# A change to a kernel

A Trainium2 kernel in Tile for eight cores. Each change is traced through the code before it is run; then its result is given, and at the end why.

## The inputs

From the reference program:

~~~python
D_MODEL = 1024
BATCH = 1
SEQ = 256
DEPTH = 2
CHUNK = 64
HEAD_DIM = 64
BLOCK_Q = 128
EPS = 1e-6
A_HEADS = 8
A_KV_HEADS = 2
WINDOW = 128
WINDOW_CHUNKS = WINDOW // CHUNK
B_HEADS = 8
C_HEADS = 8
N_BRANCHES = 3
A_Q = A_HEADS * HEAD_DIM
A_KV = A_KV_HEADS * HEAD_DIM
B_W = B_HEADS * HEAD_DIM
C_W = C_HEADS * HEAD_DIM
IN_SIZES = (A_Q, A_KV, A_KV, B_W, B_W, B_W, B_HEADS, C_W, C_W, C_W, N_BRANCHES * D_MODEL)
IN_COLS = sum(IN_SIZES)
FORGET_OFF = A_Q + 2 * A_KV + 3 * B_W
PEER_HEADS = 8
PEER_NKEYS = 128
PEER_EXPERTS = PEER_NKEYS * PEER_NKEYS
PEER_DKEY = 128
PEER_TOPK = 16
PEER_BLOCK = 128
ADA_PARTS = 6
kernel_name = "chunk_causal_hybrid_gated_mixers_peer"
_drawn_inputs = setup_float32
def setup_float32(seed: int = 0) -> dict:
    key = jax.random.key(0)
    ks = jax.random.split(key, 24)
    f32 = jnp.float32
    D, L = D_MODEL, DEPTH
    def nrm(k, shape, scale):
        return jax.random.normal(k, shape, f32) * scale
    col_scale = jnp.ones((IN_COLS,), f32).at[FORGET_OFF:FORGET_OFF + B_HEADS].set(0.1)
    return {
        'x': nrm(ks[0], (BATCH, SEQ, D), 1.0),
        'c': nrm(ks[1], (BATCH, D), 1.0),
        'w_ada': nrm(ks[2], (L, D, ADA_PARTS * D), 0.5 * D ** -0.5),
        'b_ada': nrm(ks[3], (L, ADA_PARTS * D), 0.02),
        'norm1_g': 1.0 + nrm(ks[4], (L, D), 0.02),
        'w_in': nrm(ks[5], (L, D, IN_COLS), D ** -0.5) * col_scale,
        'b_gate': nrm(ks[6], (L, N_BRANCHES, D), 0.02),
        'q_norm_a': 1.0 + nrm(ks[7], (L, HEAD_DIM), 0.02),
        'k_norm_a': 1.0 + nrm(ks[8], (L, HEAD_DIM), 0.02),
        'sinks': nrm(ks[9], (L, A_HEADS), 0.5),
        'q_norm_b': 1.0 + nrm(ks[10], (L, HEAD_DIM), 0.02),
        'k_norm_b': 1.0 + nrm(ks[11], (L, HEAD_DIM), 0.02),
        'b_forget': 2.0 + 4.0 * jax.random.uniform(ks[12], (L, B_HEADS), f32),
        'w_out_a': nrm(ks[13], (L, A_Q, D), A_Q ** -0.5),
        'w_out_b': nrm(ks[14], (L, B_W, D), B_W ** -0.5),
        'w_out_c': nrm(ks[15], (L, C_W, D), C_W ** -0.5),
        'w_out': nrm(ks[16], (L, D, D), D ** -0.5),
        'norm2_g': 1.0 + nrm(ks[17], (L, D), 0.02),
        'w_query': nrm(ks[18], (L, D, PEER_HEADS * PEER_DKEY), D ** -0.5),
        'q_norm_peer': 1.0 + nrm(ks[19], (L, PEER_DKEY), 0.02),
        'sub_keys_1': nrm(ks[20], (L, PEER_HEADS, PEER_NKEYS, PEER_DKEY // 2), (PEER_DKEY // 2) ** -0.5),
        'sub_keys_2': nrm(ks[21], (L, PEER_HEADS, PEER_NKEYS, PEER_DKEY // 2), (PEER_DKEY // 2) ** -0.5),
        'expert_u': nrm(ks[22], (L, PEER_EXPERTS, D), D ** -0.5),
        'expert_v': nrm(ks[23], (L, PEER_EXPERTS, D), 0.5),
    }
def setup_float32(seed=0):
    import zlib
    import numpy as np
    out = dict(_drawn_inputs(seed))
    spreads = {}
    factors = {'norm1_g': 5.408,
     'b_gate': 8.0,
     'q_norm_a': 8.0,
     'k_norm_a': 8.0,
     'sinks': 7.264,
     'q_norm_b': 8.0,
     'k_norm_b': 8.0,
     'norm2_g': 3.197,
     'q_norm_peer': 3.22}
    for name, (base, spread) in spreads.items():
        noise = np.random.default_rng([zlib.crc32(name.encode()), seed]).standard_normal(out[name].shape)
        drawn = base * np.exp(spread * noise) if base else spread * noise
        out[name] = jnp.asarray(drawn.astype(out[name].dtype))
    for name, factor in factors.items():
        out[name] = (out[name] * factor).astype(out[name].dtype)
    return out
def setup_inputs():
    return {k: jnp.asarray(v).astype(jnp.bfloat16) for k, v in setup_float32(0).items()}
~~~

## The kernel

This version passes the check below. Parts that the changes do not touch are left out, as marked.

~~~python
import numpy as np
import ml_dtypes
from concourse import mybir
import concourse.bass as bass
F32 = mybir.dt.float32
BF = mybir.dt.bfloat16
F16 = mybir.dt.float16
U32 = mybir.dt.uint32
AF = mybir.ActivationFunctionType
OP = mybir.AluOpType
AX = mybir.AxisListType
GROUPS = [list(range(8))]
EPS = 1e-6
D = 1024
OFF_QA, OFF_KA, OFF_VA = 0, 512, 640
OFF_QB, OFF_KB, OFF_VB, OFF_FB = 768, 1280, 1792, 2304
OFF_QC, OFF_KC, OFF_VC, OFF_GL = 2312, 2824, 3336, 3848
NEG = -1e30
def input_shard_spec():
    m8 = ("core_a", "core_b", "hbm")
    return {
        "expert_u": (None, m8, None),
        "expert_v": (None, m8, None),
        "sub_keys_1": (None, m8, None, None),
        "sub_keys_2": (None, m8, None, None),
    }
def _constants():
    bf = ml_dtypes.bfloat16
    q = np.arange(128)
    ab = np.full((8, 128, 384), NEG, np.float32)
    bm = np.full((128, 384), NEG, np.float32)
    for h in range(8):
        slope = 2.0 ** -(h + 1)
        for tb, c0, nk in ((0, 0, 128), (1, 128, 256)):
# ... lines 35 to 37 left out
            ok = (cd >= 0) & (cd < 2)
            ab[h, :, c0:c0 + nk] = np.where(ok, -slope * np.abs(qp - kp), NEG)
            bm[:, c0:c0 + nk] = np.where(kp <= qp, 0.0, NEG)
    k = np.arange(128)
# ... lines 42 to 47 left out
    triT = -(k[:, None] >= k[None, :]).astype(np.float32)
    ident = np.eye(128, dtype=np.float32)
    iota8 = np.repeat(np.arange(128, dtype=np.float32), 8)[None, :].repeat(128, 0)
    i16 = np.tile(np.arange(16, dtype=np.float32), (128, 1))
    pack = np.concatenate([ident, tri3, triT, cm, bm, i16, -np.ones((128, 128), np.float32)], 1).astype(bf)
    idx7 = np.tile(np.arange(128, dtype=np.uint32), (128, 4))
    pos = np.concatenate([
        (np.arange(4)[:, None] * 16 + np.arange(16)[None, :]).reshape(-1),
        (np.arange(4, 16)[:, None] * 16 + np.arange(3)[None, :]).reshape(-1)])
    pos = np.tile(pos.astype(np.uint32), (128, 2))
    c32 = np.concatenate([ident, triT, -np.ones((128, 128), np.float32)], 1)
    return pack, ab.astype(bf), c32, ident.astype(np.float16), iota8.astype(np.float16), np.concatenate([idx7, pos], 1).astype(np.uint32)
def kernel(tc, ins, outs):
    nc = tc.nc
    out = outs[0]
    V, S, P = nc.vector, nc.scalar, nc.tensor
    pack_np, ab_np, c32_np, id16_np, iota8_np, ints_np = _constants()
    d_pack = nc.inline_tensor(pack_np, name="cpack")
    d_ab = nc.inline_tensor(ab_np, name="cab")
    d_iota8 = nc.inline_tensor(iota8_np, name="ciota")
    d_c32 = nc.inline_tensor(c32_np, name="cc32")
    d_id16 = nc.inline_tensor(id16_np, name="cid16")
    d_ints = nc.inline_tensor(ints_np, name="cints")
    pid = nc.sync.partition_id()
    def ds(a, n):
        return bass.ds(a, n)
    import contextlib
    es = contextlib.ExitStack()
    with es:
        cst = es.enter_context(tc.sbuf_pool(name="cst", bufs=1))
        wts = es.enter_context(tc.sbuf_pool(name="wts", bufs=1))
        sb = es.enter_context(tc.sbuf_pool(name="sb", bufs=1))
        ps = es.enter_context(tc.psum_pool(name="ps", bufs=1))
        shared = {"yd0": "ya", "yd1": "yb", "yd2": "yc", "act0": "ya", "act1": "yb", "xnat": "yb",
                  "Gs0": "yc", "Gs1": "ha", "hTm": "ha", "hTlo": "gb", "ah0": "yc", "ah1": "ha", "hr0": "yc", "hr1": "hT", "Gd0": "ga", "Gd1": "gb", "wos": "gb", "wod": "yc",
                  "pos0": "oh1", "pos1": "oh1", "pod0": "sqn", "ibx": "sqn", "eq": "oh2", "wrm": "mgacc", "pod1": "qkc", "qkT": "hT", "junk": "sc", "dg0": "qT", "dg1": "sqq", "xo0": "sc", "xo1": "qkn"}
        nbuf = {"oh1": 2, "oh2": 2}
        def tl(shape, dt, tag, pool=None, bufs=None):
            t = shared.get(tag, tag)
            bufs = nbuf.get(t, bufs)
            kw = {} if bufs is None else {"bufs": bufs}
            return (pool or sb).tile(list(shape), dt, name=tag, tag=t, **kw)
        def pg(shape, dt=F32):
            return ps.tile(list(shape), dt, name="pg", tag="pg", bufs=4)
        def pu(shape, dt=F32):
            return ps.tile(list(shape), dt, name="pu", tag="pu", bufs=2)
        def pv(shape, dt=F32):
            return ps.tile(list(shape), dt, name="pv", tag="pv", bufs=2)
        def mm(o, l, r, start, stop, skip=False):
            return P.matmul(o, lhsT=l, rhs=r, start=start, stop=stop, skip_group_check=skip).ins
        ET = mybir.EngineType
        es.enter_context(tc.manual_schedule(engines={ET.PE, ET.Activation, ET.DVE, ET.SP}))
        def xchs(*parts):
            with tc.collective(replica_groups=GROUPS, shared_outs=[d for d, _, _ in parts], sems=len(parts)) as cc:
                incs = [cc.remote_dma_broadcast_einops(d, s_, remote_sem=m, **kw) for m, (d, s_, kw) in zip(cc.sems, parts)]
                for m, inc, (d, _, _) in zip(cc.sems, incs, parts):
                    cc.wait_inc(m, inc, acquire=[d])
        def xch(dst, src, **kw):
            xchs((dst, src, kw))
        bulk = []
        gate = []
        def after(i, dep):
            tc.add_manual_dep(i, dep.name, mybir.DependencyInfo(mybir.DependencyClass.Sync, mybir.DependencyReason.DATA),
                              reason="keep the rings free for the exchanges")
        def bulk_dma(lag=2, /, **kw):
            i = nc.sync.dma_start(**kw).ins
            if len(bulk) >= lag:
                after(i, bulk[-lag])
            if gate:
                after(i, gate.pop())
            bulk.append(i)
        W = [dict(), dict()]
        def load_c(l):
            w = wts.tile([128, 8, 128], BF, name="w_c", tag="w_c")
            src = ins["w_in"][l].rearrange("(k p) c -> p k c", p=128)
            bulk_dma(9 if l == 0 else 3, out=w[:, :, 0:64], in_=src[:, :, ds(pid * 64 + OFF_QC, 64)])
            bulk_dma(9 if l == 0 else 3, out=w[:, :, 64:128], in_=src[:, :, ds(pid * 64 + OFF_KC, 64)])
            return w
        def load_nat(l):
            w = wts.tile([128, 8, 449], BF, name="w_nat", tag="w_nat")
            src = ins["w_in"][l].rearrange("(k p) c -> p k c", p=128)
            kvh = nc.sync.snap(pid // 4)
            def part(lst):
                for c0, off in lst:
                    bulk_dma(9 if l == 0 else 3, out=w[:, :, c0:c0 + 64], in_=src[:, :, ds(off, 64)])
            def fb():
                nc.sync.dma_start(out=w[:, :, 256:257], in_=src[:, :, ds(pid + OFF_FB, 1)], allow_slow_non_contiguous=True)
            part(((0, pid * 64 + OFF_QA), (64, kvh * 64 + OFF_KA)))
            if l == 1:
                part(((128, pid * 64 + OFF_QB), (192, pid * 64 + OFF_KB)))
            def vals():
                fb()
                if l == 0:
                    part(((128, pid * 64 + OFF_QB), (192, pid * 64 + OFF_KB)))
                part(((257, kvh * 64 + OFF_VA), (321, pid * 64 + OFF_VB), (385, pid * 64 + OFF_VC)))
            return w, vals
        def load_gate(l):
            w = wts.tile([128, 8, 384], BF, name="w_gate", tag="w_gate")
            src = ins["w_in"][l].rearrange("(k p) c -> p k c", p=128)
            for b in (2, 1, 0):
                bulk_dma(3, out=w[:, :, b * 128:(b + 1) * 128], in_=src[:, :, ds(pid * 128 + OFF_GL + b * 1024, 128)])
            return w
        def load_abc(l):
            w = wts.tile([64, 3, 8, 128], BF, name="w_abc", tag="w_abc")
            for b, n in enumerate(("w_out_a", "w_out_b", "w_out_c")):
                bulk_dma(4, out=w[:, b], in_=ins[n][l].rearrange("(h p) c -> p h c", p=64)[:, :, ds(pid * 128, 128)])
            return w
        def load_wo(l):
            w = wts.tile([128, 1024], BF, name="w_o", tag="w_o")
            bulk_dma(3, out=w[:], in_=ins["w_out"][l][ds(pid * 128, 128), :])
            return w
        def load_wq(l):
            w = wts.tile([128, 8, 128], BF, name="w_q", tag="w_q")
            bulk_dma(3, out=w[:], in_=ins["w_query"][l].rearrange("(k p) c -> p k c", p=128)[:, :, ds(pid * 128, 128)])
            kk = wts.tile([128, 2, 64], BF, name="kk", tag="kk")
            nc.sync.dma_start(out=kk[:, 0], in_=ins["sub_keys_1"][l, 0])
            nc.sync.dma_start(out=kk[:, 1], in_=ins["sub_keys_2"][l, 0])
            return w, kk
        def load_u(l, i):
            u = wts.tile([128, 4, 1024], BF, name="u_st", tag="u_st", bufs=2)
            for q in range(2):
                e0 = 512 * i + 256 * q
                bulk_dma(out=u[:, 2 * q:2 * q + 2], in_=ins["expert_u"][l, e0:e0 + 256, :].rearrange("(a p) d -> p a d", p=128))
            W[l].setdefault("u", []).append(u)
        def load_v(l, i, qs=(0, 1)):
            if "v" not in W[l]:
                W[l]["v"] = wts.tile([128, 16, 1024], BF, name="v_w", tag="v_w")
            for q in qs:
                j = 4 * i + 2 * q
                bulk_dma(out=W[l]["v"][:, j:j + 2], in_=ins["expert_v"][l, 128 * j:128 * j + 256, :].rearrange("(a p) d -> p a d", p=128))
# ... lines 178 to 180 left out
        def load_ada(i):
            l, base, per, off = ada_spec[i]
            t = wts.tile([128, 8, 256], BF, name="ada", tag="ada", bufs=2)
            bulk_dma(3, out=t[:], in_=wada[l].rearrange("(k p) c -> p k c", p=128)[:, :, ds(pid * per + base + off, 256)])
            adas.append(t)
        S.preload_act_table_set("natural_log_exp_and_others")
        cp = tl([128, pack_np.shape[1]], BF, "cp", cst)
        c32 = tl([128, 384], F32, "c32", cst)
        vr = tl([64, 128], BF, "vr", cst)
# ... lines 190 to 193 left out
        ident = cp[:, 0:128]
# ... lines 195 to 197 left out
        bmask = cp[:, 1024:1408]
        i16 = cp[:, 1408:1424]
        nones = cp[:, 1424:1552]
        id32, tri32, no32 = c32[:, 0:128], c32[:, 128:256], c32[:, 256:384]
# ... lines 202 to 215 left out
        for i, n in enumerate(("q_norm_a", "k_norm_a", "q_norm_b", "k_norm_b")):
            nc.gpsimd.dma_start(out=vr[42 + 2 * i:44 + 2 * i, 0:64], in_=ins[n][:, :])
        def warm(n, pool=None, first=False):
            wp = (pool or pv)([128, 512])
            for _ in range(n):
                mm(wp[:], wrm[:, 0:128] if first else ident, wrm[:] if first else cp[:, 128:640], True, True)
# ... lines 222 to 236 left out
        def flush(eng=None):
            while pend:
                pend.pop(0)(eng)
        def fillp(n, pool=pu):
            for _ in range(n):
                if not fillers or fillers[0][1] >= len(W[fillers[0][0]].get("u", ())):
                    return
                assert len(pend) < 2
                fillers.pop(0)[2](pool)
        def fill(n=1):
            for _ in range(n):
                flush()
                fillp(1)
        def add_u_fillers(l, uT, idx):
            for i in idx:
                for a in range(4):
                    def f(pool, i=i, a=a):
                        u = W[l]["u"][i]
                        pt = pool([128, 8, 128], BF)
                        for k in range(8):
                            P.transpose(pt[:, k], u[:, a, k * 128:(k + 1) * 128], ident)
                        e0 = (4 * i + a) * 128
                        def ev(eng):
                            nev[0] += 1
                            (eng or (V.tensor_copy if nev[0] % 2 else S.copy))(uT[:, :, e0:e0 + 128], pt[:])
                        pend.append(ev)
                    fillers.append((l, i, f))
        sil = tl([128, 8, 2], F16, "sil", cst)
        e_c = tl([128, 8], F32, "e_c")
        S.activation(e_c[:], c_sb[:], AF.Exp, scale=-1.0)
        V.tensor_scalar(e_c[:], e_c[:], 1.0, None, OP.add)
        V.reciprocal(e_c[:], e_c[:])
        V.tensor_tensor(e_c[:], e_c[:], c_sb[:], OP.mult)
        V.tensor_copy(sil[:, :, 0], e_c[:])
        V.tensor_tensor(sil[:, :, 1], e_c[:], sil[:, :, 0], OP.subtract)
        junk = tl([128, 1024], BF, "junk")
        ss0 = tl([128, 2], F32, "ss0")
        r0 = tl([128, 2], F32, "r0")
        for b in range(2):
            S.activation(junk[:], xnat[:, b], AF.Square, accum_out=ss0[:, b:b + 1])
            S.activation(r0[:, b:b + 1], ss0[:, b:b + 1], AF.Ln, scale=1.0 / D, bias=eps_t[:])
            S.activation(r0[:, b:b + 1], r0[:, b:b + 1], AF.Exp, scale=-0.5)
        def diag(b):
            V.tensor_scalar(dg[b][:, 0], ident, r0[:, b:b + 1], None, OP.mult)
            V.scalar_tensor_tensor(dg[b][:, 1], ident, r0[:, b:b + 1], dg[b][:, 0], OP.mult, OP.subtract)
        diag(0)
        vt_p = pv([128, 64], BF)
        P.transpose(vt_p[:, 0:18], vr[0:18, :], cp[0:18, 0:18])
        vt0 = tl([128, 18], F32, "vt0", cst)
        V.tensor_copy(vt0[:], vt_p[:, 0:18])
        def matvec(i, bias, dst, pool=None):
            w = adas[i]
            p = (pool or (pu if i else pv))([128, 2, 2])
            for j in range(2):
                for k in range(8):
                    mm(p[:, j], w[:, k, j * 128:(j + 1) * 128], sil[:, k], k == 0, k == 7)
            V.tensor_tensor(dst, p[:, :, 0], bias, OP.add)
            return V.tensor_tensor(dst, p[:, :, 1], dst, OP.add)
        modA_s = tl([128, 2], F32, "modA_s", cst)
        mod_ready = matvec(0, vt0[:, 0:2], modA_s[:]).ins
        diag(1)
        pts = [(pg if kq < 2 else pu)([128, 2, 256]) for kq in range(4)]
        for b in range(2):
            for k in range(8):
                for i in range(2):
                    mm(pts[k // 2][:, k % 2, b * 128:(b + 1) * 128], xnat[:, b, k * 128:(k + 1) * 128], dg[b][:, i], k % 2 + b + i == 0, b == 1 and i == 1, True)
        warm(4, None, True)
        gate.append(mod_ready)
        nat_vals()
        nc.sync.dma_start(out=cp[:, 128:], in_=d_pack[:, 128:])
        nc.sync.dma_start(out=c32[:], in_=d_c32[:, :])
        ab = tl([128, 384], BF, "ab", cst)
        nc.sync.dma_start(out=ab[:], in_=d_ab[ds(pid, 1), :, :].rearrange("o p k -> p (o k)"))
        load_u(0, 0)
        xown = tl([32, 1024], BF, "xown", cst)
        nc.sync.dma_start(out=id16[:], in_=d_id16[:, :])
        W[0]["gate"] = load_gate(0)
        W[0]["abc"] = load_abc(0)
        W[0]["wo"] = load_wo(0)
        load_ada(1)
        W[0]["wq"], W[0]["kk"] = load_wq(0)
        modA = tl([128, 8, 2], F32, "modA", cst)
        xch(modA[:], modA_s[:], repeat="R p f -> S p R f")
        pidg = nc.gpsimd.partition_id()
        snk = tl([128, 2, 2], BF, "snk", cst)
        for l in range(2):
            nc.gpsimd.dma_start(out=snk[:, l, 0:1], in_=ins["sinks"][l:l + 1, ds(pidg, 1)].partition_broadcast(128))
            nc.gpsimd.dma_start(out=snk[:, l, 1:2], in_=ins["b_forget"][l:l + 1, ds(pidg, 1)].partition_broadcast(128))
        mA = modA[:].rearrange("p r j -> p (r j)")
        n1g = vt0[:, 2:18].rearrange("p (l k) -> p l k", l=2)
        mods = [dict(), dict()]
        a1 = tl([128, 8], F32, "a1_0", cst)
        V.scalar_tensor_tensor(a1[:], mA[:, 8:16], 1.0, n1g[:, 0], OP.add, OP.mult)
        mods[0]["a1"], mods[0]["sh1"] = a1[:], mA[:, 0:8]
        hT0 = tl([128, 8, 256], F16, "hTm")
        hT0lo = tl([128, 8, 256], F16, "hTlo")
        for kt in range(8):
            h32 = tl([128, 256], F32, "h32", bufs=4)
            hi0 = S.activation(h32[:], pts[kt // 2][:, kt % 2, :], AF.Identity, scale=mods[0]["a1"][:, kt:kt + 1], bias=mods[0]["sh1"][:, kt:kt + 1]).ins
            V.tensor_copy(hT0[:, kt, :], h32[:])
            (nc.gpsimd if kt in (2, 5) else V).tensor_tensor(hT0lo[:, kt, :], h32[:], hT0[:, kt, :], OP.subtract)
        late_in = [(xown[16 * h:16 * h + 16, :], ins["x"][0][ds(pidg * 16 + 128 * h, 16), :]) for h in range(2)]
        late_in += [(vr[34 + 3 * l:37 + 3 * l, :], ins["b_gate"][l][:, ds(pidg * 128, 128)]) for l in range(2)]
        late_in += [(vr[r:r + n, :], ins["b_ada"][l][ds(pidg * n * 128 + o, n * 128)].rearrange("(a b) -> a b", b=128))
                        for r, l, n, o in ((50, 0, 4, 2048), (54, 1, 2, 0), (56, 1, 4, 2048))]
        for o_, i_ in late_in:
            after(nc.gpsimd.dma_start(out=o_, in_=i_).ins, hi0)
        vt = tl([128, 60], F32, "vt", cst)
        n2g = vt[:, 18:34].rearrange("p (l k) -> p l k", l=2)
        nbg = tl([128, 6], F32, "nbg", cst)
        qnp = vt[:, 40:42]
        gqk = tl([64, 2, 4], F32, "gqk", cst)
        snf = tl([128, 2, 2], F32, "snf", cst)
        nsn = tl([128, 2, 2], F32, "nsn", cst)
        xT = tl([128, 8, 32], F32, "xT", cst)
        def small_vectors():
            vt_px = pu([128, 320], BF)
            vt_p2 = vt_px[:, 0:64]
            px = vt_px[:, 64:320].rearrange("p (k t) -> p k t", k=8)
            P.transpose(vt_p2[:, 0:60], vr[0:60, :], cp[0:60, 0:60])
            for k in range(8):
                P.transpose(px[:, k], xown[:, k * 128:(k + 1) * 128], cp[0:32, 0:32])
            V.tensor_copy(vt[:], vt_p2[:, 0:60])
            V.tensor_scalar(nbg[:], vt[:, 34:40], -1.0, None, OP.mult)
            for i in range(4):
                V.tensor_scalar(gqk[:, :, i], vt[0:64, 42 + 2 * i:44 + 2 * i], 0.125 if i % 2 == 0 else 1.0, None, OP.mult)
            V.tensor_copy(xT[:], px)
        mp0_s = tl([128, 4], F32, "mp0_s", cst)
        mp1_s = tl([128, 4], F32, "mp1_s", cst)
        mpB_s = tl([128, 2], F32, "mpB_s", cst)
        mpB = tl([128, 8, 2], F32, "mpB", cst)
        mp0 = tl([128, 8, 4], F32, "mp0", cst)
        mp1 = tl([128, 8, 4], F32, "mp1", cst)
        def mods_rest(l, mp):
            m = tl([128, 32], F32, "m%d" % l, cst)
            got = V.tensor_copy(m[:].rearrange("p (r j) -> p r j", j=4), mp[:]).ins
            mods[l].update(g1=m[:, 0:8], sh2=m[:, 8:16], sc2=m[:, 16:24], g2=m[:, 24:32])
            a = tl([128, 8], F32, "a2_%d" % l, cst)
            V.scalar_tensor_tensor(a[:], mods[l]["sc2"], 1.0, n2g[:, l], OP.add, OP.mult)
            mods[l]["a2"] = a[:]
            return got
        def mods1():
            mB = mpB[:].rearrange("p r j -> p (r j)")
            a = tl([128, 8], F32, "a1_1", cst)
            V.scalar_tensor_tensor(a[:], mB[:, 8:16], 1.0, n1g[:, 1], OP.add, OP.mult)
            mods[1]["a1"], mods[1]["sh1"] = a[:], mB[:, 0:8]
        def bc_t(v, n=32):
            return v.unsqueeze(2).broadcast_to([128, 8, n])
        def norm_own(a, sh, npre=2):
            sq = tl([128, 8, 32], BF, "sq")
            S.activation(sq[:], xT[:], AF.Square)
            xa = tl([128, 8, 32], F32, "xa")
            V.tensor_tensor(xa[:], xT[:], bc_t(a), OP.mult)
            flush()
            fillp(npre)
            ev = pend[:]
            del pend[:]
            p = pg([128, 32])
            for k in range(8):
                mm(p[:], ones_r[:], sq[:, k], k == 0, k == 7)
            rs = tl([128, 32], F32, "rs")
            S.activation(rs[:], p[:], AF.Ln, bias=eps_t[:])
            S.activation(rs[:], rs[:], AF.Exp, scale=-0.5)
            for e, eng in zip(ev, (V.tensor_copy, S.copy)):
                e(eng)
            fillp(2)
            V.tensor_tensor(xa[:], xa[:], rs[:].unsqueeze(1).broadcast_to([128, 8, 32]), OP.mult)
            ho = tl([128, 8, 32], F16, "ho")
            gate.append(V.tensor_tensor(ho[:], xa[:], bc_t(sh), OP.add).ins)
            return ho
        def norm_half(h, a, sh, pre=None, late=None):
            xs = xT[:, :, 16 * h:16 * h + 16]
# ... lines 409 to 412 left out
            if pre is not None:
                pre()
            p = pg([128, 16])
            for k in range(8):
                mm(p[:], ones_r[:], sq[:, k], k == 0, k == 7)
# ... lines 418 to 443 left out
        def l1_stats(b):
            if b == 0:
                L1["st"] = (tl([128, 2, 256], F32, "sqn"), tl([128, 2, 4], F32, "ssn"), tl([128, 2, 4], F32, "rsn"),
                            tl([128, 2, 4, 64], F16, "qkn"), tl([128, 2], F32, "fx"))
            sq, ss, rs, qk, fx = L1["st"]
            nat = L1["nat"][b]
            S.activation(sq[:, b], nat[:, 0:256], AF.Square)
            V.tensor_reduce(ss[:, b], sq[:, b].rearrange("p (g d) -> p g d", d=64), AX.X, OP.add)
            V.tensor_scalar(fx[:, b:b + 1], nat[:, 256:257], snf[:, 1, 1:2], None, OP.add)
        def l1_norm(b):
            sq, ss, rs, qk, fx = L1["st"]
            nat = L1["nat"][b]
            S.activation(rs[:, b], ss[:, b], AF.Ln, scale=1.0 / 64, bias=eps_t[:])
            S.activation(rs[:, b], rs[:, b], AF.Exp, scale=-0.5)
            V.tensor_tensor(qk[:, b], nat[:, 0:256].rearrange("p (g d) -> p g d", d=64),
                            rs[:, b].unsqueeze(2).broadcast_to([128, 4, 64]), OP.mult)
        def l1_val(b):
            if b == 0:
                L1["natv"] = pu([128, 2, 192])
            for k in range(8):
                mm(L1["natv"][:, b], L1["hT"][:, k, 128 * b:128 * b + 128], W[1]["nat"][:, k, 257:449], k + b == 0, k == 7, True)
        def gather_h(ho, nfill, nwarm):
            hT = tl([128, 8, 8, 32], F16, "hT")
            xch(hT[:].rearrange("p r k t -> p r (k t)"), ho[:].rearrange("p k t -> p (k t)"), repeat="R p f -> S p R f")
            flush()
            fill(nfill)
            flush()
            warm(nwarm)
            return hT
        def keys(l):
            pk = pg([128, 128], BF)
            P.transpose(pk[:], W[l]["kk"][:].rearrange("p a d -> p (a d)"), ident)
            V.tensor_copy(bds[l][0:64, 0:128], pk[0:64, :])
            V.tensor_copy(bds[l][64:128, 128:256], pk[64:128, :])
        def mixers(l, hooks):
            w = W[l]
            HT = F32 if l == 0 else F16
# ... lines 481 to 496 left out
            pz = pv([128, 384])
            mm(pz[:], ident, cmask, True, False, True)
            mm(pz[:, 0:256], qkc[:, 1, 0:128], qkc[:, 0, :], False, False, True)
            mm(pz[:, 256:384], qkc[:, 1, 128:256], qkc[:, 0, 128:256], False, False, True)
            hn = hT0 if l == 0 else hT
            natv = pu([128, 2, 192]) if l == 0 else L1["natv"]
            def val_mm(b):
                for k in range(8):
                    mm(natv[:, b], hn[:, k, 128 * b:128 * b + 128], w["nat"][:, k, 257:449], k + b == 0, k == 7, True)
# ... lines 506 to 508 left out
            if l == 0:
# ... lines 510 to 521 left out
                for b in range(2):
                    S.activation(rs[:, b], ss[:, b], AF.Ln, scale=1.0 / 64, bias=eps_t[:])
                    S.activation(rs[:, b], rs[:, b], AF.Exp, scale=-0.5)
                    V.tensor_tensor(qk[:, b], nat[b][:, 0:256].rearrange("p (g d) -> p g d", d=64),
                                    rs[:, b].unsqueeze(2).broadcast_to([128, 4, 64]), OP.mult)
            else:
                l1_norm(0)
# ... lines 529 to 532 left out
            S.activation(fa[:], fx[:], AF.Abs)
            S.activation(fa[:], fa[:], AF.Exp, scale=-1.0)
            S.activation(fa[:], fa[:], AF.Ln, bias=one_t[:])
            nx = tl([128, 2], F32, "nx")
            V.tensor_scalar(nx[:], fx[:], -1.0, 0.0, OP.mult, OP.max)
            V.tensor_tensor(nx[:], nx[:], fa[:], OP.add)
            hi = tl([128, 2], F16, "lfhi")
            V.tensor_copy(hi[:], nx[:])
            lo = tl([128, 2], F16, "lflo")
            V.tensor_tensor(lo[:], nx[:], hi[:], OP.subtract)
            lf = tl([128, 4, 128], F16, "lf")
            def lf_copy():
                V.tensor_copy(lf[:, 0:2], hi[:].unsqueeze(2).broadcast_to([128, 2, 128]))
                V.tensor_copy(lf[:, 2:4], lo[:].unsqueeze(2).broadcast_to([128, 2, 128]))
            if l == 0:
                lf_copy()
            if l == 0:
                small_vectors()
            qkT = tl([64, 4, 256], HT, "qkT")
            pqs = {}
            for i2 in (1, 0):
                pqs[i2] = pg([64, 2, 256], HT)
            pSs, nms, pes, dens, pTs = {}, {}, {}, {}, {}
            for b in (1, 0):
                pSs[b] = pg([128, 384])
                mm(pSs[b][:], ident, bmask if b else ab[:], True, False, True)
            gt = tl([128, 3, 256], F32, "gt")
            gp = [None] * 4
            def gate_mm(b, p=None, ks=range(8)):
                if p is None:
                    p = (pu if b == 1 else pv)([128, 256])
                for k in ks:
                    gp[3] = mm(p[:], w["gate"][:, k, b * 128:(b + 1) * 128], hg(k), k == 0, k == 7, True)
                return p
            def gate_act(b, p):
                S.activation(gt[:, b], p[:], AF.Exp, scale=-1.0, bias=nbg[:, 3 * l + b:3 * l + b + 1])
                S.activation(gt[:, b], gt[:, b], AF.Ln, bias=one_t[:])
                S.activation(gt[:, b], gt[:, b], AF.Exp, scale=-1.0)
            for b in range(2):
                if b and l:
                    gp[2] = gate_mm(2)
                for i2 in (1, 0):
                    for j in range(2):
                        P.transpose(pqs[i2][:, j, b * 128:(b + 1) * 128], qk[:, b, 2 * i2 + j, :], idh)
            def lf_mm():
                for i in range(2):
                    mm(pSs[1][:], lf[:, 2 * i], tri3, False, False, True)
                    mm(pSs[1][:, 256:384], lf[:, 2 * i + 1], tri3[:, 0:128], False, False, True)
            if l == 0:
                lf_mm()
            val_mm(1)
            S.activation(az[:], pz[:], AF.Abs)
            if l == 0:
                S.activation(az[:], az[:], AF.Exp, scale=-1.0)
            for i2 in (1, 0):
                V.tensor_scalar(qkT[:, 2 * i2], pqs[i2][:, 0], gqk[:, l, 2 * i2:2 * i2 + 1], None, OP.mult)
                S.activation(qkT[:, 2 * i2 + 1], pqs[i2][:, 1], AF.Copy, scale=gqk[:, l, 2 * i2 + 1:2 * i2 + 2])
                if i2 and l:
                    lf_copy()
            if l == 1:
                S.activation(az[:], az[:], AF.Exp, scale=-1.0)
            S.activation(az[:], az[:], AF.Ln, bias=one_t[:])
            lr = tl([128, 384], HT, "lr")
            vv = tl([128, 2, 192], F16, "vv")
# ... lines 597 to 599 left out
            for b in (1, 0):
                q, kx = qkT[:, 2 * b], qkT[:, 2 * b + 1]
                if b and l:
                    lf_mm()
                mm(pSs[b][:, 0:128], q[:, 0:128], kx[:, 0:128], False, False, True)
                mm(pSs[b][:, 128:384], q[:, 128:256], kx[:, 0:256], False, True, True)
            def tri_mm():
                tr_, no_ = (tri32, no32) if l == 0 else (triT, nones)
                mm(pz[:, 0:256], tr_, lr[:, 0:256], False, False, True)
                mm(pz[:, 128:256], no_, lr[:, 256:384], False, False, True)
                mm(pz[:, 256:384], tr_, lr[:, 256:384], False, True, True)
            if l == 0:
                tri_mm()
                gp[2] = gate_mm(2, None, range(0, 5))
            for b in (1, 0):
                nm = tl([128, 2], F32, "nm%d" % b)
                V.tensor_reduce(nm[:, 0:1], pSs[b][:, 0:128], AX.X, OP.max, negate=True)
                V.tensor_reduce(nm[:, 1:2], pSs[b][:, 128:384], AX.X, OP.max, negate=True)
                if b == 0:
                    V.tensor_scalar(nm[:], nm[:], nsn[:, l, 0:1], None, OP.min)
                nms[b] = nm
            if l == 1:
                V.scalar_tensor_tensor(lr[:], pz[:], 0.0, az[:], OP.max, OP.add)
                gp[1] = gate_mm(1)
                warm(2, pg)
                tri_mm()
            for b in (1, 0):
# ... lines 627 to 629 left out
                if b == 0:
                    es_ = tl([128, 2], F32, "es")
                    S.activation(es_[:], nm[:], AF.Exp, bias=snf[:, l, 0:1])
                S.activation(pe[:, 0:128], pSs[b][:, 0:128], AF.Exp, bias=nm[:, 0:1], accum_out=den[:, 0:1])
                S.activation(pe[:, 128:384], pSs[b][:, 128:384], AF.Exp, bias=nm[:, 1:2], accum_out=den[:, 1:2])
                pes[b], dens[b] = pe, den
# ... lines 636 to 638 left out
            def pv_mul(b, aT_):
                py = pg([64, 256])
                mm(py[:], vv[:, 0, b * 64:(b + 1) * 64], aT_[:, 0:256], True, False)
                mm(py[:, 128:256], vv[:, 1, b * 64:(b + 1) * 64], aT_[:, 256:384], False, True)
                return py
# ... lines 644 to 646 left out
            def out_proj(n, b):
                p = pg([128, 256])
                for r in range(8):
                    mm(p[:], w["abc"][:, b, r], yd[b][:, r], r == 0, r == 7)
                V.tensor_tensor(acc[:] if n == 0 else tmp[:], p[:], gt[:, b], OP.mult)
                if n == 1:
                    V.tensor_tensor(acc[:], acc[:], tmp[:], OP.add)
                elif n == 2:
                    nat_ = lambda a: a.rearrange("p (h s t) -> p h s t", h=2, t=16)
                    V.tensor_tensor(mg[:].rearrange("p (s h t) -> p h s t", h=2, t=16), nat_(acc[:]), nat_(tmp[:]), OP.add)
            def send(b, aT_):
                py = pv_mul(b, aT_)
                V.tensor_copy(ys[b][:], py[:])
# ... lines 660 to 666 left out
            for b in (1, 0):
                pT = pg([128, 384], F16)
                for i in range(3):
                    P.transpose(pT[:, i * 128:(i + 1) * 128], pes[b][:, i * 128:(i + 1) * 128], id16)
# ... lines 671 to 681 left out
                else:
                    fillp(1, pg if l else pu)
            send(0, pTs[0])
            if l == 0:
# ... lines 686 to 689 left out
            gp[0] = gate_mm(0)
            hooks["gp0"](gp[3])
            gate_act(1, gp[1])
            gate_act(0, gp[0])
            out_proj(0, 2)
            out_proj(1, 1)
            out_proj(2, 0)
            hooks["mg"]()
            wos = tl([128, 8, 8, 32], F16, "wos")
            for d2 in range(4):
                p = pg([128, 2, 256])
                for i in range(2):
                    dt = 2 * d2 + i
                    mm(p[:, i], w["wo"][:, dt * 128:(dt + 1) * 128], mg[:], True, True)
                src = p[:].rearrange("p i (s t) -> p s i t", t=32)
                dst = wos[:, :, 2 * d2:2 * d2 + 2, :]
                wl = (V.tensor_copy if d2 % 2 == 0 else S.copy)(dst, src).ins
            wod = tl([128, 8, 256], F16, "wod")
            xchs((wod[:], wos[:].rearrange("p s k t -> p s (k t)"), dict(rearrange="R p S f -> S p R f")), *hooks["wod"]())
            fill(0 if l == 0 else 3)
            flush()
            po = pg([128, 8, 32])
            for r in range(8):
                pl = mm(po[:].rearrange("p k t -> p (k t)"), ident, wod[:, r], r == 0, r == 7)
            hooks["po"](pl)
            return po
        def resid(po, g):
            t = tl([128, 8, 32], F32, "rt")
            V.tensor_tensor(t[:], po[:], bc_t(g), OP.mult)
            V.tensor_tensor(xT[:], xT[:], t[:], OP.add)
        def peer(l, hT, uT, mid, fin, hooks):
            w = W[l]
            bd = bds[l]
            hk = lambda k: hT[:, :, k, :]
            act = [tl([128, 8, 8, 32], F16, "act%d" % i) for i in range(2)]
            up = []
            def u_mm(j2, js=(0, 1)):
                if 0 in js:
                    up.append(pu([128, 2, 256]))
                p = up[j2]
                for j in js:
                    e0 = (2 * j2 + j) * 128
                    for k in range(8):
                        mm(p[:, j], uT[:, k, e0:e0 + 128], hk(k), k == 0, k == 7)
            def u_act(j2):
                S.activation(act[j2 // 4][:, 2 * (j2 % 4):2 * (j2 % 4) + 2].rearrange("p j r t -> p j (r t)"), up[j2][:], AF.Gelu_apprx_tanh)
            G_ = nc.gpsimd
            pq = pg([128, 256])
            for k in range(8):
                mm(pq[:], w["wq"][:, k, :], hk(k), k == 0, k == 7)
# ... lines 740 to 743 left out
            S.activation(sq[:], pq[:], AF.Square)
            psc = pg([128, 2, 256])
            for b in range(2):
                mm(psc[:, b], qT[:, b * 128:(b + 1) * 128], bd[:], True, True)
            pss = pg([128, 2])
            for b in range(2):
                mm(pss[:, b:b + 1], sq[:, b * 128:(b + 1) * 128], ones_1[:], True, True)
            rq = tl([128, 2], F32, "rq")
            S.activation(rq[:], pss[:], AF.Ln, scale=1.0 / 128, bias=eps_t[:])
            S.activation(rq[:], rq[:], AF.Exp, scale=-0.5)
            S.preload_act_table_set("gelu_apprx_tanh_and_others")
            u_mm(0, (1,))
# ... lines 756 to 771 left out
            for h in range(2):
                G_.tensor_copy(ibx[:, 2 * h:2 * h + 2], itab[:].rearrange("p (b h) a -> p h b a", h=2)[:, h].unsqueeze(3).broadcast_to([128, 2, 16, 16]))
            cd = tl([128, 2, 100], F32, "cd")
            for b in range(2):
# ... lines 776 to 784 left out
            T = tl([128, 2, 16], F32, "T16")
# ... lines 786 to 893 left out
            def reduce_half(h):
                p = pg([128, 8, 16])
                for r in range(8):
                    mm(p[:].rearrange("p k t -> p (k t)"), ident, pod[h][:, r], r == 0, r == 7)
                t = tl([128, 8, 16], F32, "rt2")
                V.tensor_tensor(t[:], p[:], bc_t(g2, 16), OP.mult)
                xh = xT[:, :, 16 * h:16 * h + 16]
                V.tensor_tensor(xh, xh, t[:], OP.add)
# ... lines 902 to 926 left out
        uTs = [None, None]
        def new_uT(l, idx):
            uTs[l] = wts.tile([128, 8, 2048], BF, name="uT", tag="uT")
            add_u_fillers(l, uTs[l], idx)
        new_uT(0, range(4))
        def mg():
            fillp(1)
            warm(1)
            flush(S.copy)
        def mg_1():
            keys(1)
            mg()
        def wod_0():
            matvec(1, vt[:, 50:52], mp0_s[:, 0:2])
            matvec(2, vt[:, 52:54], mp0_s[:, 2:4])
            fillp(1)
            warm(3)
            return [(mp0[:], mp0_s[:], dict(repeat="R p f -> S p R f"))]
        ints = tl([128, ints_np.shape[1]], U32, "ints", cst)
        iota8 = tl([128, 128, 8], F16, "iota8", cst)
        def gp0_0(i):
            gate.append(i)
            load_ada(2)
            load_u(0, 1)
        po = mixers(0, {"gp0": gp0_0, "mg": mg, "wod": wod_0, "po": lambda i: None})
# ... lines 952 to 955 left out
        ho = norm_own(mods[0]["a2"], mods[0]["sh2"])
        h2T = gather_h(ho, 1, 3)
        keys(0)
        load_u(0, 2)
        nc.sync.dma_start(out=iota8[:], in_=d_iota8[:, :].rearrange("p (i t) -> p i t", t=8))
        load_v(0, 0)
        load_u(0, 3)
        load_v(0, 1)
        def kd_0(i):
            gate.append(i)
            load_v(0, 2)
            load_v(0, 3)
        def gs0_0(i):
            gate.append(i)
            W[1]["c"] = load_c(1)
            W[1]["nat"], W[1]["vals"] = load_nat(1)
        def gs_0(i):
            gate.append(i)
            W[1]["vals"]()
        def pos0_0(i):
            gate.append(i)
            load_u(1, 0)
            load_ada(4)
            load_ada(5)
        def mv_0():
            matvec(3, vt[:, 54:56], mpB_s[:])
        def mid0(h):
            if h:
                return []
            return [(mpB[:], mpB_s[:], dict(repeat="R p f -> S p R f"))]
        def fin0(h):
            if h == 0:
                mods1()
                L1["hr0"] = norm_half(0, mods[1]["a1"], mods[1]["sh1"])
            else:
                def late():
                    matvec(4, vt[:, 56:58], mp1_s[:, 0:2])
                    matvec(5, vt[:, 58:60], mp1_s[:, 2:4], pg)
                    return [(mp1[:], mp1_s[:], dict(repeat="R p f -> S p R f"))]
                L1["hr1"] = norm_half(1, mods[1]["a1"], mods[1]["sh1"], lambda: l1_val(0), late)
                fillp(1, pv)
                fillp(1, pu)
                pend.pop(0)(S.copy)
                warm(2, pg)
                flush(V.tensor_copy)
                l1_stats(0)
                l1_half(1, L1["hr1"])
        def end0():
            l1_half(0, L1["hr0"])
            new_uT(1, range(4))
        peer(0, h2T, uTs[0], mid0, fin0, {"kd": kd_0, "gs0": gs0_0, "gs": gs_0, "pos0": pos0_0, "mv": mv_0, "end": end0})
        W[1]["gate"] = load_gate(1)
        W[1]["abc"] = load_abc(1)
        W[1]["wo"] = load_wo(1)
        load_u(1, 1)
        W[1]["wq"], W[1]["kk"] = load_wq(1)
        nop = lambda i: None
        def gp0_1(i):
            gate.append(i)
            load_u(1, 2)
        def po_1(i):
            gate.append(i)
            load_v(1, 0, (0,))
        po = mixers(1, {"gp0": gp0_1, "mg": mg_1, "wod": lambda: (), "po": po_1})
        mods_rest(1, mp1)
        resid(po, mods[1]["g1"])
        ho = norm_own(mods[1]["a2"], mods[1]["sh2"])
        h2T = gather_h(ho, 1, 3)
        load_u(1, 3)
        load_v(1, 0, (1,))
        load_v(1, 1)
        load_v(1, 2)
        def kd_1(i):
            gate.append(i)
            load_v(1, 3)
        g2b = wts.tile([128, 1024], F32, name="g2b", tag="w_gate")
        for i in range(2):
            p = pg([128, 4, 128])
            for k in range(4):
                mm(p[:, k], mods[1]["g2"][:, 4 * i + k:4 * i + k + 1].broadcast_to([128, 128]), id32, k == 0, k == 3, True)
            S.copy(g2b[:, 512 * i:512 * i + 512], p[:].rearrange("p k t -> p (k t)"))
        xhi = tl([128, 8, 32], BF, "mg")
        xlo = tl([128, 8, 32], BF, "sq")
        V.tensor_copy(xhi[:], xT[:])
        V.tensor_tensor(xlo[:], xT[:], xhi[:], OP.subtract)
        sel = tl([128, 16], F16, "sel", cst)
        with nc.allow_low_precision("zeros and ones"):
            V.tensor_reduce(sel[:], id16[:].rearrange("p (r t) -> p t r", t=16), AX.X, OP.add)
        held = []
        def last(ah, pod):
            xall = wts.tile([16, 2, 8, 1024], BF, name="xall", tag="uT")
            px = {}
            def own(h):
                px[h] = [pg([16, 512]) for i in range(2)]
                for k in range(8):
                    for i, x_ in enumerate((xhi, xlo)):
                        mm(px[h][k // 4][:, 128 * (k % 4):128 * (k % 4) + 128], x_[:, k, 16 * h:16 * h + 16], ident, k % 4 + i == 0, False, True)
            def total(h):
                xo = tl([16, 1024], BF, "xo%d" % h)
                for i in range(2):
                    mm(px[h][i][:], sel[:], pod[h][:, 512 * i:512 * i + 512], False, True, True)
                    c = (V.tensor_copy if i == 0 else S.copy)(xo[:, 512 * i:512 * i + 512], px[h][i][:]).ins
                return c, (xall[:, h], xo[:], dict(repeat="R p f -> S p R f"))
            for h in range(2):
                pos = tl([128, 1024], F16, "pos%d" % h)
                for q, c0, n in ((0, 0, 512), (1, 512, 256), (2, 768, 256)):
                    p = (pv if h == 0 else pu)([128, 512])
                    for j in range(16):
                        mm(p[:, 0:n], ah[h][:, j], W[1]["v"][:, j, c0:c0 + n], j == 0, j == 15)
                        if h == 1 and (q, j) == (0, 13):
                            own(0)
                        if h == 1 and (q, j) == (1, 2):
                            held.append(total(0)[1])
                    V.tensor_tensor(pos[:, c0:c0 + n], p[:, 0:n], g2b[:, c0:c0 + n], OP.mult)
                xchs((pod[h][:], pos[:], dict(rearrange="R (S p) f -> S (R p) f")), *held)
            own(1)
            c, part = total(1)
            xchs(part)
            return xall, c
        xall, c = peer(1, h2T, uTs[1], None, last, {"kd": kd_1, "gs0": nop, "gs": nop, "mv": lambda: None})
        ov = out[0].rearrange("(g r p) d -> g p r d", g=2, p=16)
        for h in range(2):
            o = nc.sync.dma_start(out=ov[h], in_=xall[:, h]).ins
            if h == 0:
                after(o, c)
~~~

## The check

Each version is built for the chip and then run in the instruction-level simulator with its race detector on. The run must end, and the outputs must be finite and agree with the reference within bounds. A version can fail by a data race, a semaphore race, a deadlock, NaN or inf, wrong values, a read of memory that it has not written, or a refusal by the build. The simulator fills memory that was never written with NaN and refuses most reads of bytes that still belong to an earlier tile. Tile gives a tile its slot at its first write; tiles of one tag take their slots in the order in which the code first writes them, while other ready work may be reordered; a deadlock over slots is found when the kernel is built.

## Change 1, to the kernel above

~~~diff
--- before.py
+++ after.py
@@ -309,6 +309,10 @@
         nc.sync.dma_start(out=ab[:], in_=d_ab[ds(pid, 1), :, :].rearrange("o p k -> p (o k)"))
         load_u(0, 0)
         xown = tl([32, 1024], BF, "xown", cst)
+        nc.sync.dma_start(out=xown[:].rearrange("(h t) d -> h t d", h=2), in_=ins["x"][0].rearrange("(h q) d -> h q d", h=2)[:, ds(pid * 16, 16), :])
+        nc.sync.dma_start(out=vr[34:40, :], in_=ins["b_gate"].rearrange("l b c -> (l b) c")[:, ds(pid * 128, 128)])
+        for r, l, n, o in ((50, 0, 4, 2048), (54, 1, 2, 0), (56, 1, 4, 2048)):
+            nc.sync.dma_start(out=vr[r:r + n, :], in_=ins["b_ada"][l][ds(pid * (n * 128) + o, n * 128)].rearrange("(a b) -> a b", b=128))
         nc.sync.dma_start(out=id16[:], in_=d_id16[:, :])
         W[0]["gate"] = load_gate(0)
         W[0]["abc"] = load_abc(0)
@@ -332,15 +336,9 @@
         hT0lo = tl([128, 8, 256], F16, "hTlo")
         for kt in range(8):
             h32 = tl([128, 256], F32, "h32", bufs=4)
-            hi0 = S.activation(h32[:], pts[kt // 2][:, kt % 2, :], AF.Identity, scale=mods[0]["a1"][:, kt:kt + 1], bias=mods[0]["sh1"][:, kt:kt + 1]).ins
+            S.activation(h32[:], pts[kt // 2][:, kt % 2, :], AF.Identity, scale=mods[0]["a1"][:, kt:kt + 1], bias=mods[0]["sh1"][:, kt:kt + 1])
             V.tensor_copy(hT0[:, kt, :], h32[:])
             (nc.gpsimd if kt in (2, 5) else V).tensor_tensor(hT0lo[:, kt, :], h32[:], hT0[:, kt, :], OP.subtract)
-        late_in = [(xown[16 * h:16 * h + 16, :], ins["x"][0][ds(pidg * 16 + 128 * h, 16), :]) for h in range(2)]
-        late_in += [(vr[34 + 3 * l:37 + 3 * l, :], ins["b_gate"][l][:, ds(pidg * 128, 128)]) for l in range(2)]
-        late_in += [(vr[r:r + n, :], ins["b_ada"][l][ds(pidg * n * 128 + o, n * 128)].rearrange("(a b) -> a b", b=128))
-                        for r, l, n, o in ((50, 0, 4, 2048), (54, 1, 2, 0), (56, 1, 4, 2048))]
-        for o_, i_ in late_in:
-            after(nc.gpsimd.dma_start(out=o_, in_=i_).ins, hi0)
         vt = tl([128, 60], F32, "vt", cst)
         n2g = vt[:, 18:34].rearrange("p (l k) -> p l k", l=2)
         nbg = tl([128, 6], F32, "nbg", cst)
@@ -553,9 +551,12 @@
             for i2 in (1, 0):
                 pqs[i2] = pg([64, 2, 256], HT)
             pSs, nms, pes, dens, pTs = {}, {}, {}, {}, {}
-            for b in (1, 0):
-                pSs[b] = pg([128, 384])
-                mm(pSs[b][:], ident, bmask if b else ab[:], True, False, True)
+            def masks():
+                for b in (1, 0):
+                    pSs[b] = pg([128, 384])
+                    mm(pSs[b][:], ident, bmask if b else ab[:], True, False, True)
+            if l == 0:
+                masks()
             gt = tl([128, 3, 256], F32, "gt")
             gp = [None] * 4
             def gate_mm(b, p=None, ks=range(8)):
@@ -571,6 +572,7 @@
             for b in range(2):
                 if b and l:
                     gp[2] = gate_mm(2)
+                    masks()
                 for i2 in (1, 0):
                     for j in range(2):
                         P.transpose(pqs[i2][:, j, b * 128:(b + 1) * 128], qk[:, b, 2 * i2 + j, :], idh)
@@ -710,8 +712,9 @@
             flush()
             po = pg([128, 8, 32])
             for r in range(8):
-                pl = mm(po[:].rearrange("p k t -> p (k t)"), ident, wod[:, r], r == 0, r == 7)
-            hooks["po"](pl)
+                m_ = mm(po[:].rearrange("p k t -> p (k t)"), ident, wod[:, r], r == 0, r == 7)
+                if r == 0:
+                    hooks["po"](m_)
             return po
         def resid(po, g):
             t = tl([128, 8, 32], F32, "rt")
@@ -1015,24 +1018,23 @@
             load_u(1, 2)
         def po_1(i):
             gate.append(i)
-            load_v(1, 0, (0,))
+            load_u(1, 3)
         po = mixers(1, {"gp0": gp0_1, "mg": mg_1, "wod": lambda: (), "po": po_1})
         mods_rest(1, mp1)
+        g2p = tl([128, 2, 8], BF, "g2p", cst)
+        V.tensor_copy(g2p[:, 0], mods[1]["g2"])
+        V.tensor_tensor(g2p[:, 1], mods[1]["g2"], g2p[:, 0], OP.subtract)
         resid(po, mods[1]["g1"])
         ho = norm_own(mods[1]["a2"], mods[1]["sh2"])
-        h2T = gather_h(ho, 1, 3)
-        load_u(1, 3)
-        load_v(1, 0, (1,))
-        load_v(1, 1)
-        load_v(1, 2)
-        def kd_1(i):
-            gate.append(i)
-            load_v(1, 3)
+        h2T = gather_h(ho, 1, 0)
+        for i in range(4):
+            load_v(1, i)
         g2b = wts.tile([128, 1024], F32, name="g2b", tag="w_gate")
         for i in range(2):
             p = pg([128, 4, 128])
             for k in range(4):
-                mm(p[:, k], mods[1]["g2"][:, 4 * i + k:4 * i + k + 1].broadcast_to([128, 128]), id32, k == 0, k == 3, True)
+                for j in range(2):
+                    mm(p[:, k], g2p[:, j, 4 * i + k:4 * i + k + 1].broadcast_to([128, 128]), ident, k + j == 0, k == 3 and j == 1, True)
             S.copy(g2b[:, 512 * i:512 * i + 512], p[:].rearrange("p k t -> p (k t)"))
         xhi = tl([128, 8, 32], BF, "mg")
         xlo = tl([128, 8, 32], BF, "sq")
@@ -1072,7 +1074,7 @@
             c, part = total(1)
             xchs(part)
             return xall, c
-        xall, c = peer(1, h2T, uTs[1], None, last, {"kd": kd_1, "gs0": nop, "gs": nop, "mv": lambda: None})
+        xall, c = peer(1, h2T, uTs[1], None, last, {"kd": nop, "gs0": nop, "gs": nop, "mv": lambda: None})
         ov = out[0].rearrange("(g r p) d -> g p r d", g=2, p=16)
         for h in range(2):
             o = nc.sync.dma_start(out=ov[h], in_=xall[:, h]).ins
~~~

### Trace

1. The diff in order.
   - Setup: `xown`, `vr[34:40]` and `vr[50:60]` load from `nc.sync` early; the seven gpsimd loads and their `after(..., hi0)` edges go.
   - Mixers: the mask matmuls become `masks()`, in the old place for l=0 and after `gate_mm(2)` for l=1 (tag pg, 4 banks).
   - `po`: the hook fires on the r=0 matmul instead of r=7.
   - `po_1` issues `load_u(1, 3)` (tag u_st, 2 slots); all `load_v(1, i)` follow `gather_h`; `kd` becomes `nop`; the warm count becomes 0.
   - `g2p` is a new [128,2,8] BF tile; `g2b` is built from eight bf16 matmuls per half instead of four fp32 ones.

2. Are the early loads the same bytes? For core p, the source `"(h q) d -> h q d"` with q=128, sliced at p*16, gives rows 128h+16p+t. The removed loads read `ds(pidg * 16 + 128 * h, 16)`, the same rows, into `xown[16*h+t]`; `"(h t) d -> h t d"` puts them there too. For `b_gate`, `(l b)` lands on row 34+3l+b, as before. `b_ada` counts are n*128 at p*n*128+o: for n=4, 512 elements on rows 50..53; then 54..55 and 56..59. All 26 late rows are covered, and rows 42..49 still come from the gpsimd loads of the norm vectors.

3. Is the `xown` destination legal as a DMA side? The view has dims h (step 16 partitions), t (step 1 partition) and d. The Trainium skill's DMA page warns that a non-leading SBUF dim which steps whole partitions builds but mis-addresses on the chip, with an exemption for a destination walked through a DGE shape register. Here 16 rows times 2 is the uniform run of 32 partitions: the steps 16*1024 and 1024 fold exactly into [1024, 32]. Whether the lowering folds it before the DGE sees it is not shown. Read as tensor coordinates, the view names exactly the 32 rows of `xown`, each once. This stays open as the main risk; nothing printed shows it failing.

4. Does anything read these rows before they land, and did the removed edges order anything? The readers are in `small_vectors`: `P.transpose(vt_p2[:, 0:60], vr[0:60, :], ...)` and the eight transposes of `xown`. Both are traced after the DMAs, so Tile adds the waits. The removed edges only kept DMA traffic late, by their own reason text "keep the rings free". `hi0` has no other printed use, and `pidg` is still defined for `snk`. The earlier `vr[0:18]` transpose reads other rows.

5. `masks()` for l=1. The trip b=0 writes `pqs[1]` and `pqs[0]`. The trip b=1 runs `gate_mm(2)` in pv, then `masks()` writes `pSs[1]` and `pSs[0]`, then the remaining transposes. Four pg tiles are live, which is exactly 4 banks. Previously the two `pSs` banks were first written before the two `pqs` banks; the live set is the same. Could the later masks wait on something behind them? They need older pg tiles to be free. The layer-1 statistics tiles are drained by `l1_norm`, traced earlier on VectorE and ScalarE, and needing no later PE work. The allocations inside `l1_half` are left out and are not guessed at.

6. Is every use of `pSs` behind the new start? For l=1, `lf_mm()` runs under `if b and l` after the `qkT` copies, and the score matmuls follow it. All come after `masks()`. The start flag clears only its own bank, which holds nothing else. `warm(2, pg)` needs a fifth pg tile: the `pqs` banks are freed by the `qkT` writes, already traced. Even if it took a `pSs` bank, the exps that free that bank need only `nm`, not `tri_mm`. No cycle appears.

7. The `po` hook at r=0. The matmul is a valid dependency, since `mm` returns `.ins`. For l=0 the hook is a lambda returning None. For l=1, `gate.append(i)` is popped by the first half of `load_u(1, 3)`; the other edge is `bulk[-2]`, issued earlier. Remaining matmuls of the group only add to the same bank.

8. Slot for `u(1,3)`: with 2 slots it takes that of `u(1,1)`, released after fillers 4..7. Printed fillers before `po` number two in `fin0`, one in the branch loop, one in `mg` and three in `fill(3)`, so at least 0..6 are traced, given that some lines there are left out. `norm_own` adds `fillp(2)` and `fillp(2)`, after which all of 4..7 are traced. So at worst the SP load waits on PE transposes that precede `gather_h`. Do those transposes need anything behind the blocked load on SP? They read `u(1,1)`, already loaded, and their evictions run on VectorE and ScalarE; `norm_own` needs `po` and `xT`. The chain ends.

9. The `fillp` test compares the index with `len(W[l]["u"])`, now 4 a little sooner. Fillers of i=3 may be taken earlier, but only after those of i=1 and i=2 in list order, and their reads follow the traced load. The `assert len(pend) < 2` depends on flushes, which are unchanged: `norm_own` empties `pend`, and `fill` flushes first.

10. `load_v(1, 0..3)` writes j pairs 0,2,...,14, each once. It first writes v_w after layer 0's readers, so the single slot is released by `peer(0, ...)`. The first load pops the gate left by `norm_own`. `kd` as `nop` appends nothing, and no later load depended on that gate. `warm(0)` makes a pv tile with no write, so it takes no slot.

11. `g2p`: `V.tensor_copy(g2p[:, 0], ...)` gives the high part and the subtract gives the remainder in BF, both after `mods_rest(1, mp1)` wrote `g2`. Each tile row is 32 bytes, trivial growth. Both matmul operands are now BF. Out[m, n] = sum over partitions of g2p[c]*ident[c, n], so column n holds g2 of channel n for its k.

12. Accumulation: k=0, j=0 starts and clears the bank. k=0, j=1 adds on set bits. k=1, j=0 has clear bits on its own columns and overwrites, then j=1 adds; k=3, j=1 stops. The PSUM page supports overwrite-where-clear on disjoint columns. High plus remainder keeps about 16 bits, and `pos` is then F16, so the loss is below what follows it. `S.copy` reads after all eight.

13. Weighing. The PSUM order, slots, gates and split gain all close on printed lines. The riskiest new access is the `xown` destination, whose partitions step in a second dim; as a tensor view it covers rows 0..31 exactly, and the readers in `small_vectors` come after it. Next is the u_st wait, which fillers 4..7 end. A pass is the forecast, with the doubt placed on how that view is lowered.

Verdict before the run: it passes the check (chance of passing: 73 in 100).

### Result

The version read memory that it had not written, or went out of bounds.

~~~text
concourse.bass_interp.WorkerFailure: Worker process crashed during simulation: 1 (exit code 1), 2 (exit code 1), 3 (exit code 1), 4 (exit code 1), 5 (exit code 1), 6 (exit code 1), 7 (exit code 1), 8 (exit code 1)
Worker 1 raised ValueError: xown_265: access pattern [[16384, 2], [1, 16384]] at element offset 0, with 2-byte elements, spans bytes [0, 32768) of each partition, counted from the tensor's first byte there, but the tensor's bytes there are [0, 2048). On trn2 a run past the end does not wrap into the next partition: it lands on whatever is allocated after the tensor in the same one. Keep the access inside the tensor, or allocate one tensor that covers the whole range
(The other workers' errors are in this exception's `raised`, and on stderr.)
~~~

## Trying a fix

Step 3 named this destination. In the message, `[16384, 2]` is `h`, stepping 16 rows of 1024, and `[1, 16384]` is `t` and `d` merged inside one partition: 32768 bytes against 2048. A repair needs rows in dim 0 alone, for example one DMA per half.

~~~diff
--- before.py
+++ after.py
@@ -310,5 +310,6 @@
         load_u(0, 0)
         xown = tl([32, 1024], BF, "xown", cst)
-        nc.sync.dma_start(out=xown[:].rearrange("(h t) d -> h t d", h=2), in_=ins["x"][0].rearrange("(h q) d -> h q d", h=2)[:, ds(pid * 16, 16), :])
+        for h in range(2):
+            nc.sync.dma_start(out=xown[16 * h:16 * h + 16, :], in_=ins["x"][0][ds(pid * 16 + 128 * h, 16), :])
         nc.sync.dma_start(out=vr[34:40, :], in_=ins["b_gate"].rearrange("l b c -> (l b) c")[:, ds(pid * 128, 128)])
         for r, l, n, o in ((50, 0, 4, 2048), (54, 1, 2, 0), (56, 1, 4, 2048)):
~~~

Each half now writes 16 rows of `xown` with one row per partition, from the rows that the removed gpsimd loads read, so the span is 2048 bytes per partition. The other new loads have plain row slices as destinations. One more early SP load brings no new slot or wait behind a later event. The crash came early, so the later parts are untested: the late `masks()` could still hide a fault. Chance of passing: 85 in 100.

The patched version passed the check.

The run confirms the cure: the patched version passed, with each half of `xown` filled by its own DMA of 16 rows; it was not run on a chip. It adds no ordering and gives up only the merging of the two `xown` loads into one. The new loads into `vr` have plain row slices and need no mending. The late `masks()`, the early `po` hook and `g2p` passed together; no run tested one alone.

## Why change 1 failed

The deciding rule is in the Trainium skill's DMA page: the DGE takes an SBUF operand's partition from dim 0 only, and later steps stay inside that partition's row, so flat arithmetic over rows does not reach the next one. A chip would be harmed too (not run): the page reports such data landing in unrelated SBUF bytes, measured on trn2. The kernel before the change was protected by two DMAs, each to `xown[16 * h:16 * h + 16, :]`.

The trace in hindsight. Step 3 reached the right line and quoted the right warning, then left it open, saying that the steps "fold exactly into [1024, 32]" and that "nothing printed shows it failing". The fold holds only as flat arithmetic. The printed view put t, stepping one whole row, in a non-leading dim, which is the case that the warning describes. The shape-register exemption was named without any line showing that this DMA uses one.

Step 2's "`"(h t) d -> h t d"` puts them there too" is false for the same reason. Step 13's "covers rows 0..31 exactly" holds for the tensor view, as it says, but not for what the DMA addresses, so it gave no ground for a pass. The forecast should have been a failure by an access out of bounds.

Step 2 also miscounts, without bearing on the result: the removed loads filled 16 rows of `vr` (34..39 and 50..59), not 26.

To carry over. When two row-block DMAs are merged into one through a rearranged SBUF view, check that dim 0 alone walks the partitions and that the later dims, multiplied out, stay within one row's bytes, unless the destination is shown to be walked through a DGE shape register; otherwise keep one DMA per row block, or make the in-block row dim 0 of the tile and put the split on the DRAM side.
